# A change to a kernel

A Trainium2 kernel in Tile. Each change is traced through the code before it is run; then its result is given, and at the end why.

## The inputs

From the reference program:

~~~python
D_MODEL = 1024
BATCH = 1
SEQ = 512
DEPTH = 2
N_A_LAYERS = DEPTH // 2
N_B_LAYERS = DEPTH - N_A_LAYERS
SSM_GROUP = 16
SSM_GROUPS = D_MODEL // SSM_GROUP
SSM_STATE = 64
SSM_CHUNK = 128
DT_MIN = 1e-3
DT_MAX = 1e-1
HEAD_DIM = 64
N_HEADS = D_MODEL // HEAD_DIM
N_KV_HEADS = N_HEADS // 4
GQA_GROUP = N_HEADS // N_KV_HEADS
WINDOW = 128
ATTN_BLOCK = 128
ROPE_THETA = 500000.0
ROT_DIM = HEAD_DIM // 4
D_FF = 4 * D_MODEL
PLE_DIM = 256
RMS_EPS = 1e-6
NEG_INF = -1e30
CHUNK = 64
N_B_LAYERS_2 = DEPTH // 2
N_A_LAYERS_2 = DEPTH - N_B_LAYERS_2
SSM_EXPAND = 2
SSM_D_INNER = SSM_EXPAND * D_MODEL
SSM_HEAD_DIM = 64
SSM_HEADS = SSM_D_INNER // SSM_HEAD_DIM
SSM_GROUPS_2 = 8
SSM_HEADS_PER_GROUP = SSM_HEADS // SSM_GROUPS_2
SSM_STATE_2 = 128
SSM_CONV = 4
SSM_CONV_DIM = SSM_D_INNER + 2 * SSM_GROUPS_2 * SSM_STATE_2
SSM_IN_DIM = 2 * SSM_D_INNER + 2 * SSM_GROUPS_2 * SSM_STATE_2 + SSM_HEADS
SSD_CHUNK = CHUNK
DIFF_HEAD_DIM = 64
DIFF_V_DIM = 2 * DIFF_HEAD_DIM
def setup_inputs(seed=0):
    out = dict(first_inputs(seed))
    for name, value in second_inputs(seed + 1).items():
        if name != "x":
            out[name + "_2"] = value
    return out
def setup_inputs(seed=0):
    import zlib
    import numpy as np
    out = dict(_drawn_inputs(seed))
    spreads = {}
    factors = {'norm_mix': 4.861,
     'ssm_lambda_re': 8.0,
     'kv_norm': 8.0,
     'attn_sinks': 7.866,
     'norm_ple': 8.0,
     'a_conv_b_2': 5.488,
     'a_d_skip_2': 2.992,
     'kv_norm_g_2': 3.851,
     'b_norm_g_2': 3.664,
     'b_lambda_2': 8.0,
     'b_sub_g_2': 5.775}
    for name, (base, spread) in spreads.items():
        noise = np.random.default_rng([zlib.crc32(name.encode()), seed]).standard_normal(out[name].shape)
        drawn = base * np.exp(spread * noise) if base else spread * noise
        out[name] = __import__('jax').numpy.asarray(drawn.astype(out[name].dtype))
    for name, factor in factors.items():
        out[name] = (out[name] * factor).astype(out[name].dtype)
    return out
~~~

## The kernel

This version passes the check below. Parts that the changes do not touch are left out, as marked.

~~~python
import math
from collections import deque
from contextlib import ExitStack
import numpy as np
import concourse.bass as bass
import concourse.tile as tile
from concourse import mybir
from concourse._compat import with_exitstack
F32 = mybir.dt.float32
F32R = mybir.dt.float32r
I32 = mybir.dt.int32
ACTF = mybir.ActivationFunctionType
# ... lines 13 to 15 left out
S, D = 512, 1024
KD = D // 128
MUL, ADD, SUB, MAX, MIN = ALU.mult, ALU.add, ALU.subtract, ALU.max, ALU.min
NEG = -1e30
def constants():
# ... lines 21 to 25 left out
    cosT = np.ones((128, S), f32)
# ... lines 27 to 54 left out
class Weights:
# ... lines 56 to 63 left out
    def add(self, w, k0, kt, c0, cols, cut=128, kg=8, gain=None, early=False):
        u = len(self.units)
        self.units.append((w[k0:k0 + 128 * kt, c0:c0 + cols].rearrange("(k p) n -> p k n", p=128), kt, cols, early))
        gain = None if gain is None else (gain, k0 // 128)
# ... lines 68 to 72 left out
    def early_step(self, b, more=True):
# ... lines 74 to 81 left out
        if more and self.n_early < len(self.early):
            chunk, h = self.early[self.n_early]
            self.n_early += 1
            u, k, kn, c, cn, _ = chunk
            n = kn // 2
            raw = self.early_pool.tile([128, 512], F32, tag="eraw", name="eraw", bufs=4)
            last(nc.sync.dma_start(out=raw.rearrange("p (k n) -> p k n", k=n),
                                   in_=self.units[u][0][:, k + h * n:k + h * n + n, c:c + cn]))
# ... lines 90 to 92 left out
        if self.under_way and (len(self.under_way) > 2 or not more):
            piece, raw = self.under_way[0]
            (u, k, kn, c, cn, gain), h = piece
            if gain is not None:
                n = kn // 2
                o = self.gcol[gain[0]] + gain[1] + k + h * n
                g = self.gains[:, o:o + n].unsqueeze(2).to_broadcast([128, n, cn])
# ... lines 100 to 102 left out
            last(nc.scalar.activation(out=hi, in_=raw, func=ACTF.Copy))
            last(nc.vector.tensor_tensor(out=raw.bitcast(F32R), in0=raw, in1=hi.bitcast(F32), op=SUB))
# ... lines 105 to 118 left out
    def split_to(self, n):
        while self.split < min(n, len(self.chunks)):
            u, k, kn, c, cn, gain = chunk = self.chunks[self.split]
            self.load_to(u + self.ahead_dma)
            if self.units[u][3]:
                hi = self.hl_pool.tile([128, kn, cn], F32R, tag="whi", name="whi")
                lo = self.hl_pool.tile([128, kn, cn], F32R, tag="wlo", name="wlo")
                for i, t in enumerate((hi, lo)):
# ... lines 127 to 131 left out
            src = self.raw[u][:, k:k + kn, c:c + cn]
            if gain is not None:
                o = self.gcol[gain[0]] + gain[1] + k
                g = self.gains[:, o:o + kn].unsqueeze(2).to_broadcast([128, kn, cn])
                self.nc.gpsimd.tensor_tensor(out=src, in0=src, in1=g, op=MUL)
            hi = self.hl_pool.tile([128, kn, cn], F32R, tag="whi", name="whi")
            lo = self.hl_pool.tile([128, kn, cn], F32R, tag="wlo", name="wlo")
            self.nc.scalar.activation(out=hi, in_=src, func=ACTF.Copy)
            self.lo_eng.tensor_tensor(out=lo, in0=src, in1=hi.bitcast(F32), op=SUB)
            self.hl[self.split] = (hi, lo)
            self.split += 1
    def borrow(self, shape):
        return self.raw_pool.tile(shape, F32, tag="raw", name="lent")
    def borrow_pair(self, shape):
        return [self.hl_pool.tile(shape, F32, tag=t, name="lent") for t in ("whi", "wlo")]
# ... lines 147 to 151 left out
class Builder:
# ... lines 153 to 156 left out
    def __init__(self, ctx, tc, ins, out, dbg):
# ... lines 158 to 160 left out
        self.V, self.A, self.G, self.T = nc.vector, nc.scalar, nc.gpsimd, nc.tensor
        self.const = ctx.enter_context(tc.tile_pool(name="const", bufs=1))
        self.psum = ctx.enter_context(tc.tile_pool(name="psum", bufs=1, space=PSUM))
# ... lines 164 to 168 left out
    def add_slots(self, n, name):
        pool = self.ctx.enter_context(self.tc.tile_pool(name=name, bufs=1))
        for i in range(n):
            self.free.append((pool, f"{name}{i}"))
    def slot(self, dtype=F32, name="slot"):
        pool, tag = self.free.popleft()
        t = pool.tile([128, S], dtype, tag=tag, name=f"{name}_{self.n_slot}")
        self.n_slot += 1
        self.tag_of[id(t)] = (t, pool, tag)
        return t
    def drop(self, *tiles):
        for t in tiles:
            _, pool, tag = self.tag_of.pop(id(t))
            self.free.append((pool, tag))
    def bank(self, name="pm", ring="m"):
        self.rings[ring].rotate(-1)
        n = self.rings[ring][-1]
        return self.psum.tile([128, S], F32, tag=f"b{n}", name=name)
    def gbank(self, name="pg"):
        return self.bank(name, "g")
    def tt(self, out, a, b, op, eng=None):
        (eng or self.V).tensor_tensor(out=out, in0=a, in1=b, op=op)
    def ptt(self, out, a, b, op):
        self.G.tensor_tensor(out=out, in0=a, in1=b, op=op)
    def stt(self, out, a, s, b, op0, op1):
        self.V.scalar_tensor_tensor(out=out, in0=a, scalar=s, in1=b, op0=op0, op1=op1)
    def ts(self, out, a, s1, op0, s2=None, op1=None, eng=None):
        eng = eng or self.V
        if s2 is None:
            eng.tensor_scalar(out=out, in0=a, scalar1=s1, scalar2=None, op0=op0)
        else:
            eng.tensor_scalar(out=out, in0=a, scalar1=s1, scalar2=s2, op0=op0, op1=op1)
    def act(self, out, in_, func, **kw):
        self.A.activation(out=out, in_=in_, func=func, **kw)
    def mm(self, out, lhsT, rhs, start=True, stop=True):
        self.T.matmul(out=out, lhsT=lhsT, rhs=rhs, start=start, stop=stop)
    def tr(self, out, in_, k=128):
        self.T.transpose(out, in_, self.ident[:k, :k])
    def cload(self, name, shape, eng=None):
        t = self.const.tile(shape, F32, name=name)
        (eng or self.nc.sync).dma_start(out=t, in_=self.ins[name])
        return t
    def pair(self, src, g=None, name="x"):
        hi, lo = self.slot(F32R, name + "h"), self.slot(F32R, name + "l")
        if g is None:
            self.act(hi, src, ACTF.Copy)
            self.tt(lo, src, hi.bitcast(F32), SUB)
        else:
            self.act(hi, src, ACTF.Identity, scale=g)
            self.stt(lo, src, g, hi.bitcast(F32), MUL, SUB)
        return hi, lo
    def three(self, ps, whi, wlo, k, xh, xl, start, stop):
        self.mm(ps, whi[:, k, :], xh, start=start, stop=False)
        self.mm(ps, whi[:, k, :], xl, start=False, stop=False)
        self.mm(ps, wlo[:, k, :], xh, start=False, stop=stop)
# ... lines 224 to 237 left out
        self.V.tensor_copy(out=bits, in_=c)
        self.stt(out, p, 1.0, bits.bitcast(F32), ADD, MUL)
    def dsincos(self, so, co, x, n, pool):
        t = lambda nm: pool.tile([128, n], F32, tag="sc" + nm, name="sc" + nm, bufs=1)
# ... lines 242 to 264 left out
    def cmul(self, o_r, o_i, ar, ai, br, bi, t1, t2, t3, t4):
        self.tt(t1, ar, br, MUL)
        self.tt(t2, ai, bi, MUL)
        self.tt(t3, ar, bi, MUL)
        self.tt(t4, ai, br, MUL)
        self.tt(o_r, t1, t2, SUB)
        self.tt(o_i, t3, t4, ADD)
    def constants(self):
        V, const = self.V, self.const
        self.ident = self.cload("c_ident", [128, 128])
        self.sel2 = self.cload("c_sel2", [2, 128], self.nc.scalar)
        self.ones = const.tile([128, 128], F32, name="ones")
        V.memset(self.ones, 1.0)
        for name, eps in (("eps6", 1e-6), ("eps5", 1e-5), ("eps11", 1e-11)):
# ... lines 279 to 281 left out
    def s5(self, extra):
        nc, ins, tc = self.nc, self.ins, self.tc
        V, A, G = self.V, self.A, self.G
        with ExitStack() as cx:
            sm = cx.enter_context(tc.tile_pool(name="s5s", bufs=1))
            s2 = cx.enter_context(tc.tile_pool(name="s5t", bufs=2))
            small = lambda nm, n=32: sm.tile([128, n], F32, name=nm)
            pr = sm.tile([96, 128], F32, name="pr")
            ld = sm.tile([96, 2], F32, name="ld")
# ... lines 291 to 295 left out
            x4 = [[self.slot(F32, "x4") for _ in range(2)] for _ in range(4)]
            for i in range(2):
                for k in range(4):
                    nc.sync.dma_start(out=x4[k][i], in_=xv[:, k, 512 * i:512 * i + 512])
            b3 = lambda t: t.rearrange("p (r h) -> p r h", h=16)
            b_r, b_i, gm2, cn0, cn1, k0, k1 = (self.slot(F32, f"tmp{i}") for i in range(7))
            nc.scalar.dma_start(out=b3(gm2[0:2, :]), in_=ins["norm_mix"][0].rearrange("(r a h) -> a r h", a=2, h=16))
            nc.scalar.dma_start(out=b3(b_r), in_=ins["ssm_b_re"][0].rearrange("(r a) n h -> (a n) r h", a=2))
            nc.scalar.dma_start(out=b3(b_i), in_=ins["ssm_b_im"][0].rearrange("(r a) n h -> (a n) r h", a=2))
            gd = [self.slot(F32, f"gd{i}") for i in range(4)]
            for i in range(2):
                nc.scalar.dma_start(out=gd[i][0:1, :], in_=ins["norm_mix"][0:1, i * 512:(i + 1) * 512])
                nc.scalar.dma_start(out=gd[2 + i][0:1, :], in_=ins["ssm_d"][:, i * 512:(i + 1) * 512])
            for b, cn in enumerate((cn0, cn1)):
                for i, nm in enumerate(("ssm_c_re", "ssm_c_im")):
                    nc.sync.dma_start(
                        out=cn.rearrange("p (j i n) -> p j i n", j=4, i=2)[:, :, i, :],
                        in_=ins[nm][0].rearrange("(j g) h n -> (g h) j n", g=8)[:, 4 * b:4 * b + 4, :],
                    )
            two = lambda nm, sh: [sm.tile(sh, F32, name=f"{nm}{i}") for i in range(2)]
            ptr, pti, tz = two("ptr", [128, 4, 128]), two("pti", [128, 4, 128]), two("tz", [128, 4, 128])
            qr, qn = two("qr", [128, 4, 2, 5, 16]), two("qn", [128, 4, 2, 5, 16])
            xx = [sm.tile([128, 4, 129], F32, name=f"xx{k}") for k in range(4)]
            for i in range(2):
                for t in (ptr, pti, qr, qn, tz):
                    G.memset(t[i], 0.0)
            for t in xx:
                G.memset(t[:, :, 0:1], 0.0)
            self.W.lo_eng = G
# ... lines 325 to 338 stand in the diff
            self.tr(ps[:, :96], pr, 96)
            par = small("par", 96)
            V.tensor_copy(out=par, in_=ps[:, :96])
            lr, li = par[:, 0:32], par[:, 32:64]
            dt, mag, sn, co = small("dt"), small("mag"), small("sn"), small("co")
            zz = small("zz", 64)
            wr = sm.tile([128, 9, 32], F32, name="wr")
            wi = sm.tile([128, 9, 32], F32, name="wi")
            self.dexp(dt, par[:, 64:96], 32, s2)
            self.tt(zz.rearrange("p (a n) -> p a n", a=2), par[:, 0:64].rearrange("p (a n) -> p a n", a=2),
                    dt.unsqueeze(1).to_broadcast([128, 2, 32]), MUL)
            self.dsincos(sn, co, zz[:, 32:64], 32, s2)
            t1, t2, t3, t4 = (sm.tile([128, 64], F32, name=f"tp{i}") for i in range(4))
            self.dexp(mag, zz[:, 0:32], 32, s2)
            ar = sm.tile([128, 4, 32], F32, name="ar")
            ai = sm.tile([128, 4, 32], F32, name="ai")
            cut = lambda n: (t1[:, :n], t2[:, :n], t3[:, :n], t4[:, :n])
            self.tt(ar[:, 0, :], mag, co, MUL)
            self.tt(ai[:, 0, :], mag, sn, MUL)
            den, nr, cr, ci = small("den"), small("nr"), small("cr"), small("ci")
            self.tt(den, lr, lr, MUL)
            self.tt(t1[:, :32], li, li, MUL)
            self.tt(den, den, t1[:, :32], ADD)
            V.reciprocal(out=den, in_=den)
            self.ts(nr, ar[:, 0, :], -1.0, ADD)
            self.tt(t1[:, :32], nr, lr, MUL)
            self.tt(t2[:, :32], ai[:, 0, :], li, MUL)
            self.tt(cr, t1[:, :32], t2[:, :32], ADD)
            self.tt(cr, cr, den, MUL)
            self.tt(t1[:, :32], ai[:, 0, :], lr, MUL)
            self.tt(t2[:, :32], nr, li, MUL)
            self.tt(ci, t1[:, :32], t2[:, :32], SUB)
# ... lines 371 to 394 stand in the diff
            self.cmul(ar[:, 2:4, :], ai[:, 2:4, :], ar[:, 0:2, :], ai[:, 0:2, :], b2(ar), b2(ai), *map(v2, (t1, t2, t3, t4)))
            rho = small("rho")
            self.tt(rho, mag, mag, MUL)
            self.tt(rho, rho, rho, MUL)
            apr = sm.tile([128, 32, 3], F32, name="apr")
            api = sm.tile([128, 32, 3], F32, name="api")
            aqr = sm.tile([128, 32, 4], F32, name="aqr")
            aqi = sm.tile([128, 32, 4], F32, name="aqi")
            for src, p3, q4 in ((ar, apr, aqr), (ai, api, aqi)):
                for s in range(3):
                    V.tensor_copy(out=p3[:, :, s], in_=src[:, 2 - s, :])
                V.tensor_copy(out=q4, in_=src.rearrange("p k n -> p n k"))
            p1, p2 = small("p1"), small("p2")
            a, b = co, sn
            for k in range(8):
                self.tt(p1, a, a, MUL)
                self.tt(p2, b, b, MUL)
                self.stt(wi[:, k + 1, :], a, 2.0, b, MUL, MUL)
                self.tt(wr[:, k + 1, :], p1, p2, SUB)
                a, b = wr[:, k + 1, :], wi[:, k + 1, :]
# ... lines 415 to 443 stand in the diff
                    m = 1 << k
                    bw = lambda t: t[:, 2 + k, o:o + n].unsqueeze(2).to_broadcast([128, n, m])
                    a, b = er[:, :, 0:m], ei[:, :, 0:m]
                    u, v = (t[:, 0:n * m].rearrange("p (r c) -> p r c", r=n) for t in eu)
                    self.tt(u, a, bw(wr), MUL)
                    self.tt(v, b, bw(wi), MUL)
                    self.tt(er[:, :, m:2 * m], u, v, SUB)
                    self.tt(u, a, bw(wi), MUL)
                    self.tt(v, b, bw(wr), MUL)
                    self.tt(ei[:, :, m:2 * m], u, v, ADD)
            def more_phases(o, n):
                dst = [t[:, o % 16:o % 16 + n, :] for t in ph]
# ... lines 456 to 476 stand in the diff
                v = ps.rearrange("p (r n) -> p r n", r=4)
                for dst, p0 in ((ptr[j % 2], 0), (pti[j % 2], 64)):
# ... lines 479 to 509 stand in the diff
                    for s in range(4):
                        nc.sync.dma_start(
# ... lines 512 to 517 stand in the diff
                xn = s2.tile([128, 4, 2, 4, 16], F32, tag="xn", name="xn", bufs=1)
                for s in range(4):
                    self.act(xn[:, :, :, s, :].rearrange("c r a h -> c (r a) h"),
                             xj[s].rearrange("c (g h) -> c g h", h=16), ACTF.Copy, scale=r4[:, s:s + 1])
                ps = self.gbank()
                for p in range(4):
                    self.tr(ps[:, p * 128:(p + 1) * 128], xn[:, p].rearrange("c a s h -> c (a s h)"))
                u = s2.tile([128, 4, 128], F32, tag="u", name="u")
                A.copy(out=u.rearrange("p r c -> p (r c)"), in_=ps)
                us[j] = u
            def residual(j):
                ps, h = self.gbank(), self.slot(F32, "h")
                for s in range(4):
                    self.tr(ps[:, s * 128:(s + 1) * 128], x4[s][j // 4][:, (j % 4) * 128:(j % 4) * 128 + 128])
                A.copy(out=h.rearrange("p (c s) -> p s c", s=4), in_=ps.rearrange("p (s c) -> p s c", s=4))
                self.h.append(h)
                if j % 4 == 3:
                    self.drop(*(x4[s][j // 4] for s in range(4)))
            fed = {}
            def feed(j):
                u = us[j]
                sr, si = fed[j] = self.bank("sr"), self.bank("si")
                for p in range(4):
                    self.mm(sr[:, p * 128:(p + 1) * 128], ptr[j % 2][:, p, :], u[:, p, :])
                    self.mm(si[:, p * 128:(p + 1) * 128], pti[j % 2][:, p, :], u[:, p, :])
# ... lines 543 to 574 stand in the diff
                    self.stt(x[1][:, :, k], zi[:, :, k], -1.0, e_i[:, :, k], MUL, MUL)
                self.tt(x[2], zr, e_i, MUL)
                self.tt(x[3], zi, e_r, MUL)
            self.y = []
            def outputs(j):
                ps = self.bank()
                u = us.pop(j)
                q_r, q_n, z = qr[j % 2], qn[j % 2], tz[j % 2]
                for p in range(4):
                    o = ps[:, p * 128:(p + 1) * 128]
                    q4 = lambda t: t[:, p, :, 1:5, :].rearrange("p a t h -> p a (t h)")
                    self.mm(o, u[:, p, :], z[:, p, :], True, False)
                    self.mm(o, xx[0][:, p, 0:128], q4(q_r), False, False)
                    self.mm(o, xx[1][:, p, 0:128], q4(q_r), False, False)
                    self.mm(o, xx[2][:, p, 0:128], q4(q_n), False, False)
                    self.mm(o, xx[3][:, p, 0:128], q4(q_n), False, True)
                yg = s2.tile([128, 4, 128], F32, tag="yg", name="yg", bufs=1)
                self.act(yg.rearrange("c t (g h) -> c g t h", h=16), ps.rearrange("c (g t h) -> c g t h", t=4, h=16),
                         ACTF.Gelu_apprx_tanh)
                ps = self.bank()
                for t in range(4):
                    self.tr(ps[:, t * 128:(t + 1) * 128], yg[:, t, :])
                self.y.append(self.pair(ps, name="y"))
# ... lines 598 to 609 stand in the diff
            self.W.lo_eng = V
            for j in range(8):
                turn(j)
                if j < 7:
                    feed(j + 1)
                    setup_out(j + 1)
                outputs(j)
                residual(j)
                if j < 6:
                    setup_in(j + 2)
                    inputs(j + 2)
                    if j % 2 == 0:
                        more_phases(4 * j + 8, 8)
                if j in (2, 6):
                    self.drop(kd[j // 4])
                if j < 5:
                    next(extra, None)
                if j > 3:
                    self.glu_start(j)
    def plan(self):
        W, ins = self.W, self.ins
        W.add(ins["w_ple_proj"][0], 0, 2, 0, D, cut=512)
        glu = ins["ssm_w_glu"][0]
        for m in range(0, 8, 2):
            n = len(W.chunks)
            a = W.add(glu, 0, 8, m * 128, 256)
            b = W.add(glu, 0, 8, D + m * 128, 256)
# ... lines 637 to 643 left out
        W.add(ins["w_ple_proj"][1], 0, 2, 0, D, cut=512)
# ... lines 645 to 663 left out
        for c in range(2):
            for k0 in (0, 512):
                W.add(ins["w_kv_2"], k0, 4, D + c * 512, 512, cut=512, kg=2, gain="kv2")
# ... lines 667 to 670 left out
        for k0 in (0, 512):
            W.add(ins["b_w_out_2"][0], k0, 4, 0, 512, cut=512, kg=2)
# ... lines 673 to 683 left out
    def gemm(self, n, xs, evac, lag=0, hook=None, hook_at=None, between=None):
        kt, pend, hook_at = len(xs), deque(), lag if hook_at is None else hook_at
        for m in range(n):
            ps = self.gbank()
            for k0 in range(0, kt, 8):
                if k0 and between:
                    between(m)
                whi, wlo = self.W.take()
                for k in range(8):
                    self.three(ps, whi, wlo, k, *xs[k0 + k], k0 + k == 0, k0 + k == kt - 1)
# ... lines 694 to 700 left out
    def tokens(self, xs, evac):
        cs = [self.W.take(), self.W.take()]
        for j in range(4):
            ps = self.gbank()
            t = slice(j * 128, (j + 1) * 128)
            for k in range(8):
# ... lines 707 to 709 left out
                self.mm(o, xh[:, t], whi[:, k % 4, :], k == 0, False)
                self.mm(o, xl[:, t], whi[:, k % 4, :], False, False)
                self.mm(o, xh[:, t], wlo[:, k % 4, :], False, k == 7)
            evac(j, ps[:, :256])
    def wide_tokens(self, xs, evac):
        ps = [self.gbank() for _ in range(4)]
        for k0 in range(0, 8, 2):
            whi, wlo = self.W.take()
            for j in range(4):
                t = slice(j * 128, (j + 1) * 128)
                for k in range(2):
                    xh, xl = xs[k0 + k]
                    self.mm(ps[j], xh[:, t], whi[:, k, :], k0 + k == 0, False)
                    self.mm(ps[j], xl[:, t], whi[:, k, :], False, False)
                    self.mm(ps[j], xh[:, t], wlo[:, k, :], False, k0 + k == 7)
                if k0 == 6:
                    evac(j, ps[j])
    def square_in(self, acc, x, m, g=None, last=KD - 1):
        kw = {} if g is None else {"scale": g}
        if m == 0:
            self.act(acc, x, ACTF.Square, **kw)
        else:
            t = self.slot(F32, "sq")
            self.act(t, x, ACTF.Square, **kw)
            self.tt(acc, acc, t, ADD, self.V if m == last else self.G)
            self.drop(t)
    def sums(self, acc):
        ps = self.bank("sum")
        self.mm(ps, self.ones, acc)
        self.drop(acc)
        return ps
    def rsqrt(self, acc, n, eps):
        ps = self.sums(acc)
        r = self.slot(F32, "r")
        self.act(r, ps, ACTF.Sqrt, scale=1.0 / n, bias=eps)
        self.V.reciprocal(out=r, in_=r)
# ... lines 746 to 752 left out
        self.V.tensor_scalar(out=i, in0=v.bitcast(I32), scalar1=1, scalar2=None, op0=ALU.logical_shift_right)
        self.V.tensor_scalar(out=i, in0=i, scalar1=-1.0, scalar2=1597463007.0, op0=MUL, op1=ADD)
# ... lines 755 to 761 left out
    def column(self, r):
        ps = self.bank("col")
        for j in range(4):
            self.mm(ps[:, j:j + 1], r[0:1, j * 128:(j + 1) * 128], self.ones[0:1, 0:1])
        self.n_slot += 1
        c = self.const.tile([128, 4], F32, name=f"col{self.n_slot}")
        self.V.tensor_copy(out=c, in_=ps[:, :4])
# ... lines 769 to 771 left out
    def vectors(self):
# ... lines 773 to 785 left out
        ps = self.bank()
        self.tr(ps[:, :n], rows[:n, 0:128], n)
        self.gv = self.const.tile([128, 120], F32, name="gv")
        self.W.gains, self.W.gcol = self.gv, self.gcol
        self.A.copy(out=self.gv[:, :n], in_=ps[:, :n])
# ... lines 791 to 798 left out
        for whi, wlo, ps in self.begun:
# ... lines 800 to 802 left out
    def glu(self):
# ... lines 804 to 819 left out
        for i, (_, _, ps) in enumerate(self.begun):
# ... lines 821 to 827 left out
    def mlp(self, xs, acc, name):
        r2 = []
        def hook():
            ps = self.sums(acc)
            t = self.slot(F32, "r2")
            self.ts(t, ps, 1.0 / D, MUL, 1e-6, ADD)
            self.V.reciprocal(out=t, in_=t)
# ... lines 835 to 837 left out
        self.W.early_pool = cx.enter_context(self.tc.tile_pool(name="early" + name, bufs=1))
        for hf in range(2):
            hid = []
            def up(m, ps):
# ... lines 842 to 844 left out
                self.act(hi, a, ACTF.Square)
                self.ptt(b, a, a, MUL)
                self.tt(lo, b, hi.bitcast(F32), SUB)
# ... lines 848 to 866 left out
            def half(m):
                if hf == 0 or m < 6:
                    self.W.early_step(self)
            self.gemm(8, hid, down, between=half)
# ... lines 871 to 875 left out
    def side_input(self, i):
# ... lines 877 to 883 left out
        for k in range(2):
            ps = self.bank()
            for j in range(4):
                self.tr(ps[:, j * 128:(j + 1) * 128], nat[k][:, j * 128:(j + 1) * 128])
# ... lines 888 to 890 left out
    def project(self, i, proj):
        pt = self.side_input(i)
        yield
        for whi, wlo in [self.W.take(), self.W.take()]:
            for m in range(4):
                ps = self.gbank()
                c = slice(m * 128, (m + 1) * 128)
                for k in range(2):
                    self.mm(ps, whi[:, k, c], pt[k][0], k == 0, False)
                    self.mm(ps, whi[:, k, c], pt[k][1], False, False)
                    self.mm(ps, wlo[:, k, c], pt[k][0], False, k == 1)
                t = self.slot(F32, "proj")
                self.A.copy(out=t, in_=ps)
                proj.append(t)
                yield
        for p in pt:
            self.drop(*p)
    def ple(self, proj, xs, acc, done):
        r = []
        def evac(m, ps):
# ... lines 911 to 913 left out
            self.ptt(t, t, proj[m], MUL)
# ... lines 915 to 917 left out
        self.gemm(8, xs, evac, 1, lambda: r.append(self.rsqrt(acc, D, self.eps6)))
# ... lines 919 to 921 left out
    def first_attention(self, xs, acc):
        nc, V, A, G = self.nc, self.V, self.A, self.G
        r, col = [], []
        cx = ExitStack()
        pool = cx.enter_context(self.tc.tile_pool(name="att1", bufs=3))
        one = lambda nm, sh, dt=F32: pool.tile(sh, dt, name=nm, bufs=1)
# ... lines 928 to 935 left out
        for i in range(2):
            t = self.slot(F32, "cb")
            nc.scalar.dma_start(out=t, in_=self.ins["c_band"][:, i * S:(i + 1) * S])
            A.copy(out=band[:, i, :], in_=t)
            self.drop(t)
        turned = [self.slot(F32, "turned") for _ in range(2)]
        for t in turned:
            G.memset(t, 0.0)
        n_rope = [0]
        def rope(ps):
            x, y, sw = self.slot(F32, "rx"), self.slot(F32, "ry"), turned[n_rope[0] % 2]
            n_rope[0] += 1
            A.copy(out=y, in_=ps)
# ... lines 949 to 952 left out
            self.ptt(y, sw, sinT, MUL)
# ... lines 954 to 956 left out
        half = lambda e: slice(64 * e, 64 * e + 64)
        def hook():
            r.append(self.rsqrt(acc, D, self.eps6))
            self.tt(cosT, cosT, r[0], MUL)
            self.ptt(sinT, sinT, r[0], MUL)
# ... lines 962 to 964 left out
        def evac_k(m, ps):
            x = rope(ps)
            hi, lo = self.slot(F32R, "hi"), self.slot(F32R, "lo")
            self.act(hi, x, ACTF.Copy)
            self.tt(lo, x, hi.bitcast(F32), SUB)
            for e in range(2):
                for d in range(2):
                    nc.sync.dma_start(out=kh[2 * m + e][half(d), :].bitcast(F32), in_=hi[half(e), :].bitcast(F32))
                    nc.sync.dma_start(out=kl[2 * m + e][half(d), :].bitcast(F32), in_=lo[half(e), :].bitcast(F32))
            self.drop(x, hi, lo)
        def evac_q(m, ps):
            x = rope(ps)
            lo, a, b = self.slot(F32R, "ql"), self.slot(F32R, "qs"), self.slot(F32R, "qs")
            self.act(b, x, ACTF.Copy)
            self.act(a[half(0), :], x[half(0), :], ACTF.Copy)
            self.tt(lo, x, b.bitcast(F32), SUB)
            nc.sync.dma_start(out=a[half(1), :].bitcast(F32), in_=lo[half(0), :].bitcast(F32))
            nc.sync.dma_start(out=b[half(0), :].bitcast(F32), in_=lo[half(1), :].bitcast(F32))
# ... lines 983 to 990 left out
        def probs(h):
# ... lines 992 to 996 left out
            sm = pool.tile([128, 4], F32, tag="sm", name="sm")
            sink = sinks[:, h:h + 1]
            pt = [self.slot(F32, "pr") for _ in range(2)]
            for bb in range(2):
                ps = self.bank("sc")
                self.mm(ps, self.ident_r, band[:, bb, :], True, False)
                for b in (2 * bb, 2 * bb + 1):
                    k0 = max(0, b - 1) * 128
                    o = ps[:, 256 * (b % 2):256 * (b % 2) + 256]
                    for i, k in enumerate((kh, kl)):
                        self.mm(o, qs[h][:, b * 128:(b + 1) * 128], k[kv][:, k0:k0 + 256], False, b % 2 == 1 and i == 1)
                c2 = slice(2 * bb, 2 * bb + 2)
                V.tensor_reduce(out=mx[:, c2], in_=ps.rearrange("p (b k) -> p b k", b=2), op=MAX, axis=AX.X)
                self.ts(nm[:, c2], mx[:, c2], -0.125, MUL, neg, MIN)
                for b in (2 * bb, 2 * bb + 1):
                    c = slice(256 * (b % 2), 256 * (b % 2) + 256)
                    self.act(pt[bb][:, c], ps[:, c], ACTF.Exp, scale=0.125, bias=nm[:, b:b + 1], accum_out=sm[:, b:b + 1])
            self.act(es, nm, ACTF.Exp, bias=sink)
            self.tt(sm, sm, es, ADD)
            V.reciprocal(out=sm, in_=sm)
            for b in range(4):
                c = slice(256 * (b % 2), 256 * (b % 2) + (256 if b else 128))
                self.ts(pt[b // 2][:, c], pt[b // 2][:, c], sm[:, b:b + 1], MUL)
            pr[h] = pt
            self.drop(qs[h])
        def apply(t):
            at, tp = {}, []
            order = [(b, k) for b in range(4) for k in range(2) if b or k]
            for e in range(2):
                pt = pr.pop(2 * t + e)
                for n0 in range(0, 7, 4):
                    ps, w = self.bank("pT", "x"), self.slot(F32, "pT")
                    n = min(4, 7 - n0)
                    for i in range(n):
                        b, k = order[n0 + i]
                        c = 256 * (b % 2) + (128 * k if b else 0)
                        self.tr(ps[:, i * 128:(i + 1) * 128], pt[b // 2][:, c:c + 128])
                        at[e, b, k] = w[:, i * 128:(i + 1) * 128]
                    A.copy(out=w[:, :n * 128], in_=ps[:, :n * 128])
                    tp.append(w)
                self.drop(*pt)
            po = self.bank("o", "x")
            vs = slice(64 * (t // 2), 64 * (t // 2) + 64)
            for b in range(4):
                for k in range(2):
                    for e in range(2):
                        if b or k:
                            self.mm(po[half(e), b * 128:(b + 1) * 128], vt[b - 1 + k][:, vs], at[e, b, k], b == 0 or k == 0, k == 1)
# ... lines 1045 to 1058 left out
        self.W.lo_eng = G
        n = self.V_AT
        self.gemm(n, xs, step)
        self.tokens(xs, lambda j, ps: self.act(vt[j], ps, ACTF.Copy, scale=col[0][:, j:j + 1]))
# ... lines 1063 to 1087 left out
    def mamba(self, xs, acc1, acc2):
        nc, ins, V, A, G, const = self.nc, self.ins, self.V, self.A, self.G, self.const
# ... lines 1090 to 1093 left out
        ps = self.bank()
        self.tr(ps[:, 0:128], rows[0][:, 0:128])
        self.tr(ps[:, 128:160], rows[1][0:32, 0:128], 32)
        self.act(cw, ps[:, :160], ACTF.Copy, scale=0.5)
# ... lines 1098 to 1101 left out
        for i, nm in enumerate(("a_dt_bias_2", "a_a_log_2")):
# ... lines 1103 to 1108 left out
        ps = self.bank()
        self.mm(ps[:, :16], self.sel2, dk)
        V.tensor_copy(out=dsk, in_=ps[:, :16])
        with ExitStack() as cx:
            pool = cx.enter_context(self.tc.tile_pool(name="ssd", bufs=1))
            tok = pool.tile([128, 3, 4, 32], F32, name="tok")
            edb = pool.tile([128, 4, 32], F32, name="edb")
            acs = cx.enter_context(self.tc.tile_pool(name="acs", bufs=1, space=bass.MemoryType.DRAM)).tile([32, S], F32, name="acs")
            rr = []
            def hook():
                self.stt(acc2, acc1, 1e-5, acc2, MUL, ADD)
                rr.append(self.rsqrt(acc2, D, self.eps11))
            def scale_h():
                a = self.rsqrt(acc1, D, self.eps6)
                for m in range(KD):
                    self.stt(self.h[m], self.h[m], self.g("fin", m), a, MUL, MUL)
                self.drop(a)
            def evac_dt(ps):
                raw, rows = self.slot(F32, "dtr"), self.slot(F32, "rows")
                self.tt(raw[0:32, :], ps[0:32, :], rr[0][0:32, :], MUL)
                pt = self.bank()
                for c in range(4):
                    self.tr(pt[:, c * 32:(c + 1) * 32], raw[0:32, c * 128:(c + 1) * 128], 32)
                own = self.slot(F32, "dt")
                e, z, y, ad = (own[:, 128 * i:128 * i + 128] for i in range(4))
                v = lambda t: t.rearrange("p (c h) -> p c h", c=4)
                of = lambda i: hd[:, i, :].unsqueeze(1).to_broadcast([128, 4, 32])
                t = tok[:, 0].rearrange("p c h -> p (c h)")
                self.tt(v(t), v(pt[:, 0:128]), of(0), ADD)
# ... lines 1138 to 1140 left out
                V.reciprocal(out=z, in_=z)
# ... lines 1142 to 1150 left out
                pa = self.bank()
                for c in range(4):
                    self.mm(pa[0:32, c * 128:(c + 1) * 128], v(ad)[:, c, :], self.tri)
                A.copy(out=rows[0:32, :], in_=pa[0:32, :])
                nc.sync.dma_start(out=acs, in_=rows[0:32, :])
                pt = self.bank()
                self.mm(pt[:, 128:256], self.ones, ad)
                for c in range(4):
                    self.tr(pt[:, c * 32:(c + 1) * 32], rows[0:32, c * 128:(c + 1) * 128], 32)
                a = tok[:, 1].rearrange("p c h -> p (c h)")
                V.tensor_copy(out=a, in_=pt[:, 0:128])
                self.act(edb.rearrange("p c h -> p (c h)"), pt[:, 128:256], ACTF.Exp)
                self.tt(e, pt[:, 128:256], a, SUB)
                self.act(e, e, ACTF.Exp)
                self.tt(tok[:, 2].rearrange("p c h -> p (c h)"), e, t, MUL)
                self.drop(raw, rows, own)
# ... lines 1167 to 1170 left out
            def conv(t, ps):
                y = self.slot(F32, "cy")
                w = lambda j: cw[:, 32 * j + t:32 * j + t + 1]
                self.act(y, ps, ACTF.Identity, scale=w(3), bias=cw[:, 128 + t:129 + t])
# ... lines 1175 to 1339 left out
    def second_attention(self, xs, acc):
        nc, ins, V, A, G, const = self.nc, self.ins, self.V, self.A, self.G, self.const
# ... lines 1342 to 1347 left out
        V.tensor_reduce(out=lam[:, 0:2], in_=lamw[:, 0:2, :], op=ADD, axis=AX.X)
# ... lines 1349 to 1356 left out
        V.tensor_copy(out=dist, in_=t)
# ... lines 1358 to 1362 left out
        ks = [[self.slot(F32R, "ks") for _ in range(2)] for _ in range(8)]
# ... lines 1364 to 1388 left out
        def probs(h):
            ws = []
            mx = pool.tile([128, 2, 4], F32, tag="mx2", name="mx2")
            sm = pool.tile([128, 2, 4], F32, tag="sm2", name="sm2")
            for i in range(2):
                w = [self.slot(F32, "pr") for _ in range(3)]
                for js in ((0, 1), (2,), (3,)):
                    bank = self.bank("sc")
# ... lines 1397 to 1404 left out
                    for j in js:
                        b, o = where[j]
                        nk = 128 * (j + 1)
                        self.act(w[b][:, o:o + nk], bank[:, o:o + nk], ACTF.Exp, scale=0.125, bias=mx[:, i, j:j + 1],
                                 accum_out=sm[:, i, j:j + 1])
# ... lines 1410 to 1413 left out
            for j in range(4):
                b, o = where[j]
                nk = 128 * (j + 1)
                p0, p1 = ws[0][b][:, o:o + nk], ws[1][b][:, o:o + nk]
# ... lines 1418 to 1421 left out
        def apply(h):
# ... lines 1423 to 1442 left out
            ss = pool.tile([128, 4], F32, tag="ss2", name="ss2")
# ... lines 1444 to 1495 left out
        ss = pool.tile([128, 4, 3], F32, name="ssf", bufs=1)
# ... lines 1497 to 1524 left out
def block_kernel(ctx: ExitStack, tc: tile.TileContext, ins, out, dbg=None):
# ... lines 1526 to 1560 left out
    s1, s2, xm = b.slot(F32, "acc"), b.slot(F32, "acc"), []
# ... lines 1562 to 1577 left out
def kernel(**inputs):
# ... lines 1579 to 1582 left out
    for name, a in [(n, inputs[n]) for n in _INS] + list(constants().items()):
        a = np.ascontiguousarray(a)
        arrays[f"in_{name}_dram"] = a
        ins[name] = nc.dram_tensor(f"in_{name}_dram", a.shape, mybir.dt.from_np(a.dtype), kind="ExternalInput").ap()
# ... lines 1587 to 1591 left out
~~~

## The check

Each version is built for the chip and then run in the instruction-level simulator with its race detector on. The run must end, and the outputs must be finite and agree with the reference within bounds. A version can fail by a data race, a semaphore race, a deadlock, NaN or inf, wrong values, a read of memory that it has not written, or a refusal by the build. The simulator fills memory that was never written with NaN and refuses most reads of bytes that still belong to an earlier tile. Tile gives a tile its slot at its first write; tiles of one tag take their slots in the order in which the code first writes them, while other ready work may be reordered; a deadlock over slots is found when the kernel is built.

## Change 1, to the kernel above

~~~diff
--- before.py
+++ after.py
@@ -325,14 +325,13 @@
             self.W.split_to(2)
             lent = self.W.borrow([128, 4, 512])
             eu = [lent[:, 0, 256 * k:256 * k + 256] for k in range(2)]
-            rw = [lent[:, 1 + k, :] for k in range(3)]
+            zz4 = lent[:, 2:4, :].rearrange("p s (k r c) -> p s k r c", k=2, r=4)
             ph = self.W.borrow_pair([128, 16, 64])
             first = [sm.tile([128, 32, 16], F32, name=f"first{i}") for i in range(2)]
             G.memset(first[0][:, :, 0:1], 1.0)
             G.memset(first[1][:, :, 0:1], 0.0)
-            rt = two("rt", [128, 4, 64])
-            for t in rt:
-                G.memset(t[:, :, 0:1], 0.0)
+            rt = sm.tile([128, 2, 4, 64], F32, name="rt")
+            G.memset(rt[:, :, :, 0:1], 0.0)
             V.tensor_copy(out=pr[64:96, :].rearrange("p (a n) -> p a n", a=2),
                           in_=ld[64:96, :].unsqueeze(2).to_broadcast([32, 2, 64]))
             ps = self.bank()
@@ -371,24 +370,24 @@
             self.tt(ci, ci, den, MUL)
             gb = self.bank()
             self.mm(gb, self.sel2, gm2[0:2, :])
-            junk = self.slot(F32, "junk")
-            bbr = sm.tile([128, 32, 16], F32, name="bbr")
-            bbi = sm.tile([128, 32, 16], F32, name="bbi")
-            A.copy(out=junk, in_=gb)
-            self.ptt(b_r, b_r, junk, MUL)
-            self.ptt(b_i, b_i, junk, MUL)
-            def bbar(o, n, eng):
+            junk, gk = self.slot(F32, "junk"), self.slot(F32, "gk")
+            A.copy(out=gk, in_=gb)
+            bb = sm.tile([128, 32, 3, 16], F32, name="bb")
+            bbr, bbi = bb[:, :, 0, :], bb[:, :, 1, :]
+            def bbar(o, n):
                 s = slice(o, o + n)
                 bc = lambda t: t[:, s].unsqueeze(2).to_broadcast([128, n, 16])
                 br, bi = b3(b_r)[:, s, :], b3(b_i)[:, s, :]
                 t, u = b3(junk)[:, s, :], bbi[:, s, :]
-                self.tt(t, br, bc(cr), MUL, eng)
-                self.tt(u, bi, bc(ci), MUL, eng)
-                self.tt(bbr[:, s, :], t, u, SUB, eng)
-                self.tt(t, br, bc(ci), MUL, eng)
-                self.tt(u, bi, bc(cr), MUL, eng)
-                self.tt(u, t, u, ADD, eng)
-            bbar(0, 8, V)
+                for x in (br, bi):
+                    self.tt(x, x, b3(gk)[:, s, :], MUL)
+                self.tt(t, br, bc(cr), MUL)
+                self.tt(u, bi, bc(ci), MUL)
+                self.tt(bbr[:, s, :], t, u, SUB)
+                self.tt(t, br, bc(ci), MUL)
+                self.tt(u, bi, bc(cr), MUL)
+                self.tt(u, t, u, ADD)
+                self.act(bb[:, s, 2, :], bbr[:, s, :], ACTF.Copy, scale=-1.0)
             self.cmul(ar[:, 1, :], ai[:, 1, :], ar[:, 0, :], ai[:, 0, :], ar[:, 0, :], ai[:, 0, :], *cut(32))
             b2 = lambda t: t[:, 1:2, :].to_broadcast([128, 2, 32])
             v2 = lambda t: t.rearrange("p (k n) -> p k n", k=2)
@@ -415,29 +414,6 @@
             hop = [small(f"hop{i}") for i in range(2)]
             self.tt(hop[0], rho, wr[:, 8, :], MUL)
             self.tt(hop[1], rho, wi[:, 8, :], MUL)
-            ss, r4 = small("ss", 8), small("r4", 4)
-            for j in range(KD):
-                self.act(k0, x4[j % 4][j // 4], ACTF.Square, accum_out=ss[:, 2 * (j % 4) + j // 4:2 * (j % 4) + j // 4 + 1])
-            ss2 = ss.rearrange("p (s i) -> p s i", i=2)
-            self.tt(r4, ss2[:, :, 0], ss2[:, :, 1], ADD)
-            self.act(r4, r4, ACTF.Sqrt, scale=1.0 / D, bias=self.eps6)
-            V.reciprocal(out=r4, in_=r4)
-            c_r = sm.tile([128, 32, 16], F32, name="c_r")
-            c_i = sm.tile([128, 32, 16], F32, name="c_i")
-            for b, cn in enumerate((cn0, cn1)):
-                ps = self.bank()
-                for j in range(4):
-                    self.tr(ps[:, j * 128:(j + 1) * 128], cn[:, j * 128:(j + 1) * 128])
-                v = ps.rearrange("p (r a h) -> p r a h", a=2, h=16)
-                for dst, p0 in ((c_r, 0), (c_i, 64)):
-                    for a in range(2):
-                        A.copy(out=dst[64 * a:64 * a + 64, 16 * b:16 * b + 16, :], in_=v[p0:p0 + 64, :, a, :])
-            kd = (k0, k1)
-            for i in range(2):
-                self.ptt(gd[i][0:1, :], gd[i][0:1, :], gd[2 + i][0:1, :], MUL)
-                gb = self.bank()
-                self.mm(gb[:16, :], self.ones[0:1, :16], gd[i][0:1, :])
-                self.tt(b3(kd[i][:16, :]), b3(gb[:16, :]), self.ident[:16, :16].unsqueeze(1).to_broadcast([16, 32, 16]), MUL)
             def phases(dst, o, n, ks):
                 er, ei = dst
                 for k in ks:
@@ -456,21 +432,21 @@
                 for d, f in zip(dst, first):
                     A.copy(out=d[:, :, 0:16], in_=f[:, o:o + n, :])
                 phases(dst, o, n, range(4, 6))
-            ab = lambda t, j, n: t[:, 4 * j:4 * j + 4, :].unsqueeze(3).to_broadcast([128, 4, n, 16])
-            hb = lambda t, j, n: t[:, 4 * j:4 * j + 4, :].unsqueeze(2).to_broadcast([128, 4, n, 16])
-            pw = lambda g="pw": [s2.tile([128, 4, 4, 16], F32, tag=f"{g}{k}", name=f"{g}{k}", bufs=1) for k in range(2)]
+            def maps(out, pows, vec, j, n, part_first):
+                w = [s2.tile([128, 4, 4, 32], F32, tag=f"pw{k}", name=f"pw{k}", bufs=1)[:, :, 0:n, :] for k in range(2)]
+                sl = slice(4 * j, 4 * j + 4)
+                for k in range(2):
+                    self.tt(w[k], pows[k][:, sl, :].unsqueeze(3).to_broadcast([128, 4, n, 32]),
+                            vec[:, sl, k:k + 2, :].rearrange("p r i h -> p r (i h)").unsqueeze(2).to_broadcast([128, 4, n, 32]), MUL)
+                if part_first:
+                    for i in range(2):
+                        self.tt(out[:, :, i], w[0][:, :, :, 16 * i:16 * i + 16], w[1][:, :, :, 16 * i:16 * i + 16], SUB)
+                else:
+                    self.tt(out, w[0], w[1], SUB)
             def setup_in(j):
-                sl = slice(4 * j, 4 * j + 4)
-                pt = s2.tile([128, 4, 2, 4, 16], F32, tag="pt", name="pt")
-                A.copy(out=pt[:, :, 0, 3, :], in_=bbr[:, sl, :])
-                A.copy(out=pt[:, :, 1, 3, :], in_=bbi[:, sl, :])
-                w = [x[:, :, 0:3, :] for x in pw("pg")]
-                self.ptt(w[0], ab(apr, j, 3), hb(bbr, j, 3), MUL)
-                self.ptt(w[1], ab(api, j, 3), hb(bbi, j, 3), MUL)
-                self.ptt(pt[:, :, 0, 0:3, :], w[0], w[1], SUB)
-                self.ptt(w[0], ab(apr, j, 3), hb(bbi, j, 3), MUL)
-                self.ptt(w[1], ab(api, j, 3), hb(bbr, j, 3), MUL)
-                self.ptt(pt[:, :, 1, 0:3, :], w[0], w[1], ADD)
+                pt = s2.tile([128, 4, 2, 4, 16], F32, tag="pt", name="pt", bufs=1)
+                A.copy(out=pt[:, :, :, 3], in_=bb[:, 4 * j:4 * j + 4, 0:2, :])
+                maps(pt[:, :, :, 0:3], (apr, api), bb, j, 3, True)
                 ps = self.gbank()
                 for p in range(4):
                     self.tr(ps[:, p * 128:(p + 1) * 128], pt[:, p].rearrange("p a s h -> p (a s h)"))
@@ -479,31 +455,23 @@
                     for a in range(2):
                         A.copy(out=dst[64 * a:64 * a + 64, :, 64 * a:64 * a + 64], in_=v[p0:p0 + 64, :, 64 * a:64 * a + 64])
             def setup_out(j):
-                sl = slice(4 * j, 4 * j + 4)
-                w = pw()
                 q_r, q_n, z = qr[j % 2], qn[j % 2], tz[j % 2]
-                fr = s2.tile([128, 4, 5, 16], F32, tag="fr", name="fr", bufs=1)
-                fi = s2.tile([128, 4, 5, 16], F32, tag="fi", name="fi", bufs=1)
-                A.copy(out=fr[:, :, 0, :], in_=c_r[:, sl, :])
-                A.copy(out=fi[:, :, 0, :], in_=c_i[:, sl, :])
-                self.tt(w[0], ab(aqr, j, 4), hb(c_r, j, 4), MUL)
-                self.tt(w[1], ab(aqi, j, 4), hb(c_i, j, 4), MUL)
-                self.tt(fr[:, :, 1:5, :], w[0], w[1], SUB)
-                self.tt(w[0], ab(aqr, j, 4), hb(c_i, j, 4), MUL)
-                self.tt(w[1], ab(aqi, j, 4), hb(c_r, j, 4), MUL)
-                self.tt(fi[:, :, 1:5, :], w[0], w[1], ADD)
+                f = s2.tile([128, 4, 5, 2, 16], F32, tag="f", name="f", bufs=1)
+                A.copy(out=f[:, :, 0], in_=cc[:, 4 * j:4 * j + 4, 0:2, :])
+                maps(f[:, :, 1:5].rearrange("p r t i h -> p r t (i h)"), (aqr, aqi), cc, j, 4, False)
                 for a in range(2):
                     h = slice(64 * a, 64 * a + 64)
-                    A.copy(out=q_r[h, :, a], in_=fr[h])
-                    A.activation(out=q_n[h, :, a], in_=fi[h], func=ACTF.Copy, scale=-1.0)
+                    A.copy(out=q_r[h, :, a], in_=f[h, :, :, 0, :])
+                    A.activation(out=q_n[h, :, a], in_=f[h, :, :, 1, :], func=ACTF.Copy, scale=-1.0)
                 ps = self.gbank()
                 for p in range(4):
                     o = ps[:16, p * 128:(p + 1) * 128]
                     k4 = lambda t: t[:, p, :, 0:4, :].rearrange("p a t h -> p a (t h)")
                     self.mm(o, bbr[:, 4 * j + p, :], k4(q_r), True, False)
                     self.mm(o, bbi[:, 4 * j + p, :], k4(q_n), False, True)
-                ks = s2.tile([16, 4, 2, 4, 16], F32, tag="ks", name="ks", bufs=1)
-                A.copy(out=ks.rearrange("p r a t h -> p (r a t h)"), in_=ps[:16, :])
+                own = self.slot(F32, "ks")
+                ks = own[0:16, :].rearrange("p (r a t h) -> p r a t h", r=4, a=2, t=4)
+                A.copy(out=own[0:16, :], in_=ps[:16, :])
                 kz = ks[:, :, :, 0, :].rearrange("p r a h -> p (r a) h")
                 self.ptt(kz, kz, b3(kd[j // 4][:16, :])[:, 8 * (j % 4):8 * (j % 4) + 8, :], ADD)
                 for a in range(2):
@@ -512,6 +480,7 @@
                             out=z[64 * a + 16 * s:64 * a + 16 * s + 16, :, 64 * a + 16 * s:64 * a + 64],
                             in_=ks[:, :, a, 0:4 - s, :].rearrange("p r t h -> p r (t h)"),
                         )
+                self.drop(own)
             us = {}
             def inputs(j):
                 xj = [x4[s][j // 4][:, 128 * (j % 4):128 * (j % 4) + 128] for s in range(4)]
@@ -543,32 +512,30 @@
             def turn(j):
                 sr, si = fed.pop(j)
                 o, q = 4 * (j % 4), slice(4 * j, 4 * j + 4)
-                A.copy(out=rt[j % 2][:, :, 1:64], in_=rho[:, q].unsqueeze(2).to_broadcast([128, 4, 63]))
+                for k in range(2):
+                    A.copy(out=rt[:, k, :, 1:64], in_=rho[:, q].unsqueeze(2).to_broadcast([128, 4, 63]))
                 e_r, e_i = (t[:, o:o + 4, :].unsqueeze(2).to_broadcast([128, 4, 2, 64]) for t in ph)
                 sr, si = (t.rearrange("p (r s c) -> p r s c", r=4, s=2) for t in (sr, si))
-                z = [t.rearrange("p (s r c) -> p s r c", s=2, r=4) for t in rw]
-                zr, t, zi = (t.rearrange("p s r c -> p r s c") for t in z)
-                def scan(z, half):
-                    w = z[:, half].rearrange("p r c -> p (r c)")
-                    V.tensor_tensor_scan(out=w, data0=rt[j % 2].rearrange("p r c -> p (r c)"), data1=w, initial=0.0, op0=MUL, op1=ADD)
+                zr, zi = (zz4[:, :, k].rearrange("p s r c -> p r s c") for k in range(2))
+                t = lent[:, 1, :].rearrange("p (s r c) -> p r s c", s=2, r=4)
+                def scan(half):
+                    w = lent[:, 2 + half, :]
+                    V.tensor_tensor_scan(out=w, data0=rt.rearrange("p k r c -> p (k r c)"), data1=w, initial=0.0, op0=MUL, op1=ADD)
                 self.tt(zr, sr, e_r, MUL)
                 self.tt(t, si, e_i, MUL)
                 self.tt(zr, zr, t, ADD)
-                scan(z[0], 0)
                 self.tt(zi, si, e_r, MUL)
                 self.tt(t, sr, e_i, MUL)
                 self.tt(zi, zi, t, SUB)
-                scan(z[2], 0)
-                ri = lent[:, 1:4:2, :].rearrange("p k (s r c) -> p k s r c", s=2, r=4)
-                ends, begins = ri[:, :, 0, :, 63], ri[:, :, 1, :, 0]
+                scan(0)
+                ends, begins = zz4[:, 0, :, :, 63], zz4[:, 1, :, :, 0]
                 c1, c2 = (t[:, 0:8].rearrange("p (k r) -> p k r", k=2) for t in (t1, t2))
                 self.tt(c1, ends, hop[0][:, q].unsqueeze(1).to_broadcast([128, 2, 4]), MUL)
                 self.tt(c2, ends, hop[1][:, q].unsqueeze(1).to_broadcast([128, 2, 4]), MUL)
                 self.tt(begins, begins, c1, ADD)
                 self.tt(begins[:, 0, :], begins[:, 0, :], c2[:, 1, :], SUB)
                 self.tt(begins[:, 1, :], begins[:, 1, :], c2[:, 0, :], ADD)
-                scan(z[0], 1)
-                scan(z[2], 1)
+                scan(1)
                 x = [t[:, :, 1:129].rearrange("p r (s c) -> p r s c", s=2) for t in xx]
                 self.tt(x[0], zr, e_r, MUL)
                 for k in range(2):
@@ -598,12 +565,35 @@
             self.h = []
             phases(first, 0, 32, range(4))
             more_phases(0, 4)
+            bbar(0, 8)
             setup_in(0)
+            ss, r4 = small("ss", 8), small("r4", 4)
+            for j in range(KD):
+                self.act(k0, x4[j % 4][j // 4], ACTF.Square, accum_out=ss[:, 2 * (j % 4) + j // 4:2 * (j % 4) + j // 4 + 1])
+            ss2 = ss.rearrange("p (s i) -> p s i", i=2)
+            self.tt(r4, ss2[:, :, 0], ss2[:, :, 1], ADD)
+            self.act(r4, r4, ACTF.Sqrt, scale=1.0 / D, bias=self.eps6)
+            V.reciprocal(out=r4, in_=r4)
             inputs(0)
             feed(0)
-            bbar(8, 24, G)
-            self.drop(b_r, b_i, gm2, cn0, cn1, junk, *gd)
+            cc = sm.tile([128, 32, 3, 16], F32, name="cc")
+            for b, cn in enumerate((cn0, cn1)):
+                ps = self.bank()
+                for j in range(4):
+                    self.tr(ps[:, j * 128:(j + 1) * 128], cn[:, j * 128:(j + 1) * 128])
+                v = ps.rearrange("p (r a h) -> p r a h", a=2, h=16)
+                for i, p0, sc in ((0, 0, 1.0), (1, 64, 1.0), (2, 0, -1.0)):
+                    for a in range(2):
+                        self.act(cc[64 * a:64 * a + 64, 16 * b:16 * b + 16, i, :], v[p0:p0 + 64, :, a, :], ACTF.Copy, scale=sc)
+            kd = (k0, k1)
+            for i in range(2):
+                self.ptt(gd[i][0:1, :], gd[i][0:1, :], gd[2 + i][0:1, :], MUL)
+                gb = self.bank()
+                self.mm(gb[:16, :], self.ones[0:1, :16], gd[i][0:1, :])
+                self.tt(b3(kd[i][:16, :]), b3(gb[:16, :]), self.ident[:16, :16].unsqueeze(1).to_broadcast([16, 32, 16]), MUL)
             setup_out(0)
+            bbar(8, 24)
+            self.drop(b_r, b_i, gm2, cn0, cn1, junk, gk, *gd)
             setup_in(1)
             inputs(1)
             more_phases(4, 4)
~~~

### Trace

**Step 1. Hunks in order.**
- Setup: `rw` goes. `zz4` views `lent[:, 2:4, :]` as `p s k r c`. `rt` becomes one tile `[128, 2, 4, 64]`, column 0 cleared.
- `bbar`: slots `junk` and `gk`; `bb` `[128, 32, 3, 16]` holds real, imaginary and negated real; all of it on the Vector engine.
- The `ss`/`r4`, `c_r`/`c_i` and `kd` block leaves its place.
- `maps` replaces `ab`, `hb`, `pw`. `pt` drops to one buffer. `f` replaces `fr`/`fi`. `ks` moves into a slot.
- `turn`: one scan of 512 per half.
- Tail: `bbar(0, 8)`, then `ss`/`r4` after `setup_in(0)`; `cc` and `kd` after `feed(0)`; `bbar(8, 24)` after `setup_out(0)`.

**Step 2. The scan layout.** Each `lent[:, 2 + half, :]` is 512 wide and splits as k=2, r=4, c=64. `zr` is `zz4[:, :, 0]`, permuted to `p r s c` = [128, 4, 2, 64], which matches `sr` and `e_r`. The temporary `t` is `lent[:, 1, :]`, disjoint from `eu` in row 0 and from rows 2 and 3. Does one scan over eight segments leak state? `data0` is `rt` flattened, 512 long. Its elements 0, 64, ..., 448 are zero by `G.memset(rt[:, :, :, 0:1], 0.0)`, and the rest come from `rho` through `for k in range(2): A.copy(out=rt[:, k, :, 1:64]...)`. A zero multiplier restarts the state at each segment, so segments stay separate.

**Step 3. The hop between halves.** `ends` is `zz4[:, 0, :, :, 63]`, [128, 2, 4], read after `scan(0)`. `begins` is `zz4[:, 1, :, :, 0]`, updated before `scan(1)`. Real gets c1[0] − c2[1], imaginary c1[1] + c2[0], the complex product. In half 1 the multiplier at c=0 is zero, so the value in `begins` starts the segment. Both `zr` and `zi` are complete before `scan(0)`, as a joint scan needs. Later reads `zr`, `zi[:, :, k]` give r, c shapes as before.

**Step 4. Is `maps` the complex product?** For k=0 the vector slice is entries 0:2, (re, im), multiplied by the real power. For k=1 it is entries 1:3, (im, −re), multiplied by the imaginary power. Subtracting gives pr·re − pi·im and pr·im + pi·re. Both signs are right. The slice merges `(i h)` with steps 16 and 1, hence 32 contiguous. Operands are [128, 4, n, 32], three free dimensions, all in SBUF from partition 0.

**Step 5. Shapes of its outputs.** In `setup_in`, `out[:, :, i]` of `pt[:, :, :, 0:3]` is [128, 4, 3, 16], and `w[0][:, :, :, 16*i:16*i+16]` with n=3 is the same. Position 3 is `pt[:, :, :, 3]`, [128, 4, 2, 16], copied from `bb[..., 0:2, :]`. In `setup_out`, `f[:, :, 1:5]` folds to [128, 4, 4, 32]; `f[:, :, 0]` is [128, 4, 2, 16]. `f[h, :, :, 0, :]` is [64, 4, 5, 16], equal to `q_r[h, :, a]`; the imaginary part goes negated to `q_n`, as before.

**Step 6. `bbar`.** b_r and b_i are first scaled by `gk`, copied from `gb`. Then t = br·cr, u = bi·ci, bbr = t − u; t = br·ci, u = bi·cr, u = t + u in `bbi`. Last, entry 2 gets −bbr. Does each group get scaled exactly once? `bbar(0, 8)` covers 0..7, `bbar(8, 24)` covers 8..31: disjoint. `setup_in(0)` and `setup_in(1)` read groups 0..7; `setup_in(2)`, in loop trip 0, reads 8..11, after the second call. `setup_out(0)` reads `bbr` groups 0..3. `junk` is written in the same rows before each read.

**Step 7. Names and first writers in the tail.** `cc`, `kd` and `r4` are closure names of `s5`. `r4` is bound before `inputs(0)`; `cc` and `kd` before `setup_out(0)`. `cc` gets, for a in 0..1 and b in 0..1, entries 0, 1 and 2 from transposed rows 0:64, 64:128 and 0:64 with scales 1, 1, −1. Two a by two b cover all 128 partitions and all 32 groups. `k0` is scratch for the Square, then becomes `kd[0]`, in program order; `kd` writes 16 partitions and only those are read.

**Step 8. PSUM tags.** Between `feed(0)` and `turn(0)`, `self.bank()` is now called four times (two for `cc`, two for `kd`) while `sr` and `si` still await `turn(0)`. The ring's size is in left-out lines. If the ring is short, do the `cc` transposes wait for ever? They would wait for `turn(0)`'s reads of `sr`, `si`. Those reads need `ph`, `lent` and the feed matmuls, none of which depends on `cc` or `kd`; and `turn` first-writes no tile of a contested tag. `setup_in(1)` waits behind `setup_out(0)` for tags `pw0`/`pw1`, but `turn(0)` does not need it. Ready work may be reordered, so no cycle forms. The loop shows the same distance: after `feed(1)` come two banks in `outputs(0)` and two in `side_input` before `turn(1)`.

**Step 9. Slots.** Peak before the drop: 8 `x4`, 7 `tmp`, 4 `gd`, `junk`, `gk`, one `ks` = 22. Does the queue run dry? At `residual(3)` the code holds 8 `x4`, 8 for `y`, 4 `h`, one `kd`: 21, plus at least the side input's pairs and two `proj` tiles, more than 22. `self.drop(own)` follows the last DMA of `own`, and `self.drop(b_r, ...)` follows `bbar(8, 24)` and the `kd` and `cc` reads. No accessor comes after a drop.

**Step 10. Space.** `bb` against `bbr`/`bbi`: 6144 − 4096 = +2048 bytes. `cc` against `c_r`/`c_i`: +2048. `rt`: 2048 either way. `pt`: −2048. `pw` and `pg`: 4 × 1024 becomes 2 × 2048, zero. `fr`/`fi`: 2560 to 2560. `ks`: −2048. The net is zero.

**Step 11. Engine rules.** The `ks` slice `own[0:16, :]` is SBUF; GpSimd's `kz` addition touches SBUF only, as the Trainium skill's PSUM page requires, and `gb` is read by ACT or Vector. In DMAs `ks[:, :, a, 0:4 - s, :]` keeps partition as dim 0, which the DMA page demands. The -1 scale with Copy is a plain immediate. Vector inputs in `maps` and `turn` all start at partition 0, so the quadrant hang does not arise. Waits come from Tile for the tiles rewritten singly: `rt` over the previous trip's scans, and `pt` over its transposes.

**Step 12. Weighing.** No printed line yields a fault. The riskiest new access is the extra bank use while `sr` and `si` are live; it is closed by `turn(0)` reading only `feed(0)`'s results, `ph`, `rho` and `lent`. Values agree by the sign check on entries 0:2 and 1:3. The forecast is a pass; what remains open is a tag clash or ring detail in left-out lines.

Verdict before the run: it passes the check (chance of passing: 88 in 100).

### Result

The version passed the check.

## Why change 1 passed

A near version read memory that it had not written, or went out of bounds:

~~~text
RuntimeError: Attempt to read data for psum tensor pm_486 (id: 10) accessed memory that's potentially conflicting with
  - si_449 (line 186, id: 6)
~~~

From that version to this one:

~~~diff
--- before.py
+++ after.py
@@ -371,5 +371,6 @@
             gb = self.bank()
             self.mm(gb, self.sel2, gm2[0:2, :])
-            junk = self.slot(F32, "junk")
+            junk, gk = self.slot(F32, "junk"), self.slot(F32, "gk")
+            A.copy(out=gk, in_=gb)
             bb = sm.tile([128, 32, 3, 16], F32, name="bb")
             bbr, bbi = bb[:, :, 0, :], bb[:, :, 1, :]
@@ -380,5 +381,5 @@
                 t, u = b3(junk)[:, s, :], bbi[:, s, :]
                 for x in (br, bi):
-                    self.tt(x, x, b3(gb)[:, s, :], MUL)
+                    self.tt(x, x, b3(gk)[:, s, :], MUL)
                 self.tt(t, br, bc(cr), MUL)
                 self.tt(u, bi, bc(ci), MUL)
@@ -593,5 +594,5 @@
             setup_out(0)
             bbar(8, 24)
-            self.drop(b_r, b_i, gm2, cn0, cn1, junk, *gd)
+            self.drop(b_r, b_i, gm2, cn0, cn1, junk, gk, *gd)
             setup_in(1)
             inputs(1)
~~~

The weak place is the norm gain that `bbar` needs twice. `gb` first holds the `self.sel2` product over 128 partitions; the moved loop `for i in range(2)` then rebinds `gb = self.bank()` and writes only `gb[:16, :]`. `bbar` is a closure, so by Python's rule it looks names up when called: `bbar(0, 8)` runs before that loop, `bbar(8, 24)` after it. The new line `A.copy(out=gk, in_=gb)` takes the gain into an SBUF slot while `gb` is still the right tile; `gk` is not rebound in the printed code and is dropped only after `bbar(8, 24)`.

The near version read `b3(gb)[:, s, :]` instead. Its second call reads the last `kd` bank: 16 partitions written, 128 read. The message fits: `pm_486` conflicts with `si_449`. The pair is likely the second `kd` bank and `feed(0)`'s `si`: `bank` is called four more times after `si`, and ids 6 and 10 differ by four. The deciding rules are the closure lookup in the code and the checker's refusal of bytes still belonging to an earlier tile. The old kernel was protected by `A.copy(out=junk, in_=gb)`, with `b_r` and `b_i` scaled before the rebinding.

On a chip. No chip run of this version is shown, and a pass in the simulator leaves that open.

The trace in hindsight. The forecast was right, but the trace did not reach the main risk. Step 6 wrote "scaled by `gk`, copied from `gb`" and asked only whether each group is scaled once; it did not see that `gb` is rebound before `bbar(8, 24)`. Step 12 named the extra banks instead. Step 1's "all of it on the Vector engine" is false: in `bbar` the negated entry of `bb` is written by `self.act`, and `gk` by `A.copy`, both on the Scalar engine. Step 12's "reading only" is too narrow, since `turn(0)` also reads `hop` and `rt`. Neither slip touches the forecast. The byte sums of step 10 and the 22 slots of step 9 recount correctly. Step 8's `side_input` comparison and step 9's side input and `proj` tiles rest on left-out lines that define `extra`; step 8's ring size is also unprinted. The pass settles, for the check, its doubts about a slot deadlock, space and ring length.

To carry over. When a helper that reads a PSUM tile through a closure is called again later, look for a rebinding of that name and for the tile's bank being taken in between; an SBUF copy made at once under a name of its own closes both.
